# A change to a kernel

A Trainium2 kernel in Tile. Each change is traced through the code before it is run; then its result is given, and at the end why.

## The inputs

From the reference program:

~~~python
D_MODEL = 1024
BATCH = 1
SEQ = 4096
DEPTH = 1
DEC_BATCH = 8
DEC_SEQ = 8
PAST_LEN = 4096
PAGE_SIZE = 128
HEAD_DIM = 64
ATTN_HEADS = D_MODEL // 128
KV_HEADS = max(1, ATTN_HEADS // 4)
Q_PER_KV = ATTN_HEADS // KV_HEADS
ATTN_DIM = ATTN_HEADS * HEAD_DIM
KV_DIM = KV_HEADS * HEAD_DIM
WINDOW = 128
ATTN_BLOCK = WINDOW
MEM_HEADS = 4
MEM_DIM = MEM_HEADS * HEAD_DIM
N_MEM = 256
CONV_DIM = D_MODEL - ATTN_DIM - MEM_DIM
CONV_W = 3
CONV_BUF = CONV_W - 1
MIX_DIM = CONV_DIM + ATTN_DIM + MEM_DIM
IN_DIM = 4 * CONV_DIM + 2 * ATTN_DIM + 2 * KV_DIM + 2 * MEM_DIM
RMS_EPS = 1e-6
kernel_name = "hymba_conv_swa_sink_memxattn_step"
_drawn_inputs = setup_inputs
def setup_inputs(seed: int = 0) -> dict:
    key = jax.random.key(seed)
    ks = jax.random.split(key, 20)
    f32 = jnp.float32
    nrm = lambda k, shp, sc: jax.random.normal(k, shp, f32) * sc
    return {
        "x_prompt": nrm(ks[0], (BATCH, SEQ, D_MODEL), 1.0),
        "x_sample": nrm(ks[1], (DEC_BATCH, DEC_SEQ, D_MODEL), 1.0),
        "mem_prompt": nrm(ks[2], (BATCH, N_MEM, D_MODEL), 1.0),
        "cache_win_k": nrm(ks[3], (DEPTH, DEC_BATCH, WINDOW, KV_HEADS, HEAD_DIM), 1.0),
        "cache_win_v": nrm(ks[4], (DEPTH, DEC_BATCH, WINDOW, KV_HEADS, HEAD_DIM), 1.0),
        "state_conv": nrm(ks[5], (DEPTH, DEC_BATCH, CONV_BUF, CONV_DIM), 1.0),
        "cache_mem_k": nrm(ks[6], (DEPTH, DEC_BATCH, N_MEM, MEM_HEADS, HEAD_DIM), 1.0),
        "cache_mem_v": nrm(ks[7], (DEPTH, DEC_BATCH, N_MEM, MEM_HEADS, HEAD_DIM), 1.0),
        "norm_pre": 1.0 + nrm(ks[8], (DEPTH, D_MODEL), 0.05),
        "norm_post": 1.0 + nrm(ks[9], (DEPTH, D_MODEL), 0.05),
        "norm_mem": 1.0 + nrm(ks[10], (DEPTH, D_MODEL), 0.05),
        "w_in": nrm(ks[11], (DEPTH, D_MODEL, IN_DIM), D_MODEL ** -0.5),
        "conv_w": nrm(ks[12], (DEPTH, CONV_W, CONV_DIM), CONV_W ** -0.5),
        "attn_sinks": nrm(ks[13], (DEPTH, ATTN_HEADS), 0.5),
        "w_mem_kv": nrm(ks[14], (DEPTH, D_MODEL, 2 * MEM_DIM), D_MODEL ** -0.5),
        "w_out": nrm(ks[15], (DEPTH, MIX_DIM, D_MODEL), MIX_DIM ** -0.5),
    }
def setup_inputs(seed=0):
    import zlib
    import numpy as np
    out = dict(_drawn_inputs(seed))
    spreads = {}
    factors = {'attn_sinks': 8.0}
    for name, (base, spread) in spreads.items():
        noise = np.random.default_rng([zlib.crc32(name.encode()), seed]).standard_normal(out[name].shape)
        drawn = base * np.exp(spread * noise) if base else spread * noise
        out[name] = jnp.asarray(drawn.astype(out[name].dtype))
    for name, factor in factors.items():
        out[name] = (out[name] * factor).astype(out[name].dtype)
    return out
~~~

## The kernel

This version passes the check below. Parts that the changes do not touch are left out, as marked.

~~~python
from contextlib import ExitStack
import concourse.bass as bass
import concourse.tile as tile
from concourse import mybir
from concourse.masks import make_identity
from concourse._compat import with_exitstack
F32 = mybir.dt.float32
F32R = mybir.dt.float32r
U8 = mybir.dt.uint8
AF = mybir.ActivationFunctionType
ALU = mybir.AluOpType
AX = mybir.AxisListType
P = 128
D = 1024
KT = D // P
KH = KT // 2
HD = 64
NS = 64
NB = 8
NT = 4096 + NS
HW = 260
NBLK = NT // (2 * HW)
CT = 256
# ... lines 24 to 27 left out
PRODUCTS = (("A11", "B11"), ("A12", "B21"), ("S2", "T2"), ("S3", "T3"), ("S1", "T1"), ("S4", "B22"), ("A22", "T4"))
NP_ = len(PRODUCTS)
PHASES = (((8, 9), (14, 15), (16, 17), (12, 13)), ((0, 1), (2, 3), (4, 5), (6, 7)), ((10, 11), (18, 19), (20, 21)))
PLAIN_BLOCKS = 2
def f(ap):
    return ap.bitcast(F32)
@with_exitstack
def hybrid_layer(ctx: ExitStack, tc: tile.TileContext, a: dict):
    nc = tc.nc
    TE, V, S, G, DMA = nc.tensor, nc.vector, nc.scalar, nc.gpsimd, nc.sync
    const = ctx.enter_context(tc.tile_pool(name="const", bufs=1))
    tiny = ctx.enter_context(tc.tile_pool(name="tiny", bufs=3))
    gpre = const.tile([P, KT], F32, name="gpre")
    DMA.dma_start(gpre, a["gpre"])
# ... lines 42 to 44 left out
    G.memset(mhalf, -0.5)
    gmem = const.tile([P, KT], F32, name="gmem")
    convw = const.tile([P, 2, 3], F32, name="convw")
    zs = const.tile([P, 14, NS], F32, name="zs")
    mix_s = const.tile([P, 8, NS], F32, name="mix_s")
    rowd = [tc.dram_tile([2 * HW], F32, name=f"rowd{b}") for b in range(NBLK)]
    hd = [{o: tc.dram_tile([P, KH, HW], F32, name=f"hd{b}_{o}") for o in ("B12", *(o for _, o in PRODUCTS))}
          for b in range(NBLK)]
# ... lines 53 to 56 left out
    pa = ExitStack()
    wa = pa.enter_context(tc.tile_pool(name="wa", bufs=3 * NP_))
    wb_stack = ExitStack()
    wb = wb_stack.enter_context(tc.tile_pool(name="wb", bufs=NP_, side="right"))
    psa = ExitStack()
    hxp = pa.enter_context(tc.tile_pool(name="hx", bufs=6))
    hp = pa.enter_context(tc.tile_pool(name="hp", bufs=2))
    own = ExitStack()
    def open_phase(ph):
        nonlocal tp, zp, natp, pa2, pa1
        tp = own.enter_context(tc.tile_pool(name=f"t{ph}", bufs=(6, 9, 4)[ph]))
        if ph == 0:
            natp = own.enter_context(tc.tile_pool(name="nat", bufs=2))
        zp = own.enter_context(tc.tile_pool(name=f"z{ph}", bufs=(5, 7, 3)[ph]))
        if ph != 1:
            psa.close()
            pa2 = psa.enter_context(tc.tile_pool(name=f"pa{ph}", bufs=2, space=bass.MemoryType.PSUM))
            if ph == 2:
                pa1 = psa.enter_context(tc.tile_pool(name="pa1", bufs=1, space=bass.MemoryType.PSUM))
    tp = zp = natp = pa2 = pa1 = None
    def accumulator(i, w, name):
        if w == 2:
            return pa2.tile([P, 2, 512], F32, tag="xy"[i % 2], name=name, bufs=2 if pa1 is None else 1)
        return pa1.tile([P, 1, 512], F32, tag="xy"[i % 2], name=name)
    def z_tile(w, name):
        return zp.tile([P, w, 2, HW], F32, tag=f"z{w}", name=name)
    late = []
    def flush():
# ... lines 85 to 92 stand in the diff
        return (wa if qi < 3 else wb).tile([P, 2, 512], F32R, tag="w", name=name)
    def w_raw(pair, o):
        return a["w_in"][pair[int(o[1]) - 1]][:, 512 * (int(o[2]) - 1) : 512 * int(o[2])]
    def w_split(w, raw):
        S.copy(w[:, 0], raw)
        V.tensor_tensor(w[:, 1], raw, f(w[:, 0]), op=ALU.subtract)
    def w_load(ph, qi, o):
        pair = PHASES[ph][qi]
        raw = temp(f"wr{ph}_{qi}{o}")[:, :512]
        DMA.dma_start(raw, w_raw(pair, o) if o[0] == "A" else sd[pair][o])
        return raw
    def w_sums(pair, step, keep):
        t = sums_of.setdefault(pair, {})
        if step == 0:
            for o in ("A21", "A22", "A11", "A12"):
                t[o] = temp(f"ws{pair[0]}{o}")[:, :512]
                DMA.dma_start(t[o], w_raw(pair, o))
        elif step == 1:
            s1 = temp(f"ws{pair[0]}S1")[:, :512]
            V.tensor_tensor(s1, t["A21"], t["A22"], op=ALU.add)
            V.tensor_tensor(t["A22"], s1, t["A11"], op=ALU.subtract)
            keep("S2", t["A22"])
            V.tensor_tensor(t["A21"], t["A11"], t["A21"], op=ALU.subtract)
            keep("S3", t["A21"])
            keep("S1", s1)
        else:
            V.tensor_tensor(t["A12"], t["A12"], t["A22"], op=ALU.subtract)
            keep("S4", t["A12"])
    sums_of = {}
    def to_dram(pair):
        sd[pair] = {}
        def keep(o, t):
            sd[pair][o] = tc.dram_tile([P, 512], F32, name=f"sd{pair[0]}{o}")
            store(sd[pair][o], t)
        return keep
    def x_load(b, o):
        kh, g0 = int(o[1]) - 1, (2 * b + int(o[2]) - 1) * HW
        t = hxp.tile([P, KH, HW], F32, tag="hx", name=f"x{b}{o}")
        g = g0
        while g < g0 + HW:
            src, off, n = (a["xt0"], g, 320) if g < 320 else (a["xt"][(g - 320) // 384], (g - 320) % 384, 384)
            w = min(n - off, g0 + HW - g)
            DMA.dma_start(t[:, :, g - g0 : g - g0 + w], src[:, KH * kh : KH * kh + KH, off : off + w])
            g += w
        return t
# ... lines 138 to 152 stand in the diff
            return
        b, i = divmod(j, 5)
        if i == 0:
# ... lines 156 to 178 stand in the diff
        if o in ("T1", "T2"):
            ops[o] = hxp.tile([P, KH, HW], F32, tag="hx", name=f"x{ph}_{b}{o}")
            x, y = ("B12", "B11") if o == "T1" else ("B22", "T1")
        else:
            x, y = ("B22", "B12") if o == "T3" else ("B21", "T2")
            ops[o] = ops["B12"] if o == "T3" else ops["B21"]
        V.tensor_tensor(ops[o], ops[x], ops[y], op=ALU.subtract)
        if ph == 1:
            store(hd[b][o], ops[o])
    def split(src, name):
        hi = hp.tile([P, KH, HW], F32R, tag="hi", name=f"hi{name}")
        lo = hp.tile([P, KH, HW], F32R, tag="lo", name=f"lo{name}")
        S.copy(hi, src)
        V.tensor_tensor(lo, src, f(hi), op=ALU.subtract)
        return hi, lo
    def product(w, h, bank, first=True, last=True):
        i = 0
        for k in range(KH):
            ks = slice(k * P, (k + 1) * P)
            for l, r in ((w[:, 0, ks], h[0][:, k]), (w[:, 0, ks], h[1][:, k]), (w[:, 1, ks], h[0][:, k])):
                TE.matmul(bank[:, :HW], l, r, start=first and i == 0, stop=last and i == 3 * KH - 1)
                i += 1
    def evict(p, banks, z1, z2):
        c = banks[:, :, :HW]
        h = lambda z, half: z[:, :, half]
        add = lambda dst, other: V.tensor_tensor(dst, c, other, op=ALU.add)
        if p == 0:
            S.copy(h(z2, 1), c)
# ... lines 207 to 221 left out
    def tokens(b):
        return slice(2 * HW * b, 2 * HW * (b + 1))
    def finish_parts(b, z, idx, zsi):
        z = flat(z)
        if b == 0:
            S.copy(zs[:, zsi, :], z[:, :NS])
        if idx == 0 and b == NBLK - 1:
            kl = temp("kl")
            S.copy(kl[:, :P], z[:, 2 * HW - P :])
            store(a["o_kp"], kl[:, :P])
        hi = temp(f"zh{b}_{idx}")[:, : 2 * HW].bitcast(F32R)
        S.copy(hi, z)
        lo = (temp("kl_")[:, : 2 * HW] if idx == 0 else z).bitcast(F32R)
        V.tensor_tensor(lo, z, f(hi), op=ALU.subtract)
        store(f(qd[0, idx, :, tokens(b)]), f(hi))
        store(f(qd[1, idx, :, tokens(b)]), f(lo))
    def finish_v(b, z):
        t = temp(f"v{b}")[:, : 2 * HW]
        S.copy(t, flat(z))
        if b == 0:
            S.copy(zs[:, 5, :], t[:, :NS])
        if b == NBLK - 1:
            store(a["o_vp"], t[:, 2 * HW - P :])
        store(vd[:, tokens(b)], t)
    def finish_gate(b, z, idx, zsi):
        z = flat(z)
        th = temp(f"th{b}_{idx}")[:, : 2 * HW]
        S.activation(th, z, AF.Tanh, scale=0.5)
        V.scalar_tensor_tensor(th, th, 1.0, z, op0=ALU.add, op1=ALU.mult)
        if b == 0:
            S.copy(zs[:, zsi, :], th[:, :NS])
# ... lines 253 to 257 left out
        S.activation(th, zg, AF.Tanh, scale=0.5)
        V.scalar_tensor_tensor(zg, th, 1.0, zg, op0=ALU.add, op1=ALU.mult)
    def finish_conv(b, ct, zc, zh, zg, zb):
# ... lines 261 to 264 left out
        V.scalar_tensor_tensor(zg, zb, 0.5, zg, op0=ALU.mult, op1=ALU.mult)
# ... lines 266 to 278 left out
        if b == NBLK - 1:
            store(a["o_convp"][ct], ub_prev[ct])
        acc = temp(f"cacc{b}_{ct}")[:, :n]
        parts = [(ub, acc[:, ns:n], m, None)]
        if ns:
            parts.append((us, acc[:, :ns].rearrange("p (b t) -> p b t", b=NB), 8, 1))
        for u, dst, w, batched in parts:
            for i in range(3):
                src = u[:, :, i : i + w] if batched else u[:, i : i + w]
                if i == 0:
                    V.tensor_scalar(dst, src, convw[:, ct, 0:1], None, op0=ALU.mult)
                else:
                    V.scalar_tensor_tensor(dst, src, convw[:, ct, i : i + 1], dst, op0=ALU.mult, op1=ALU.add)
        V.tensor_tensor(acc, acc, zg, op=ALU.mult)
        store(md[ct, :, tokens(b)], acc)
        if ns:
            S.copy(mix_s[:, ct, :], acc[:, :ns])
    def finish(ph, b, zz, second):
        jobs = []
        for qi, pair in enumerate(PHASES[ph]):
            z, ct = zz[qi // 2][second][:, qi % 2], pair[second]
            if ct < 8:
                if not second and qi % 2:
                    jobs.append(lambda z=z, c=ct // 4: finish_conv_gate(b, c, z))
                elif second and qi % 2:
                    z1, z2 = zz[qi // 2]
                    zq = z1[:, 0], z2[:, 0], z1[:, 1], z2[:, 1]
                    jobs.append(lambda zq=zq, c=ct // 4: finish_conv(b, c, *zq))
            elif ct == 13:
                jobs.append(lambda z=z: finish_v(b, z))
            elif ct in (8, 9, 14, 15, 16, 17):
                idx, zsi = (ct - 6, ct + 4) if ct < 12 else (ct - 10, ct - 8)
                jobs.append(lambda z=z, idx=idx, zsi=zsi: finish_gate(b, z, idx, zsi))
            else:
                idx, zsi = (0, 4) if ct == 12 else (ct - 9, ct) if ct < 12 else (ct - 15, ct - 18)
                jobs.append(lambda z=z, idx=idx, zsi=zsi: finish_parts(b, z, idx, zsi))
        return jobs
    ws = {}
    hs = {}
    xs = {}
    steps = [(ph, b, p) for ph in range(3) for b in range(0 if ph else PLAIN_BLOCKS, NBLK) for p in range(NP_)]
    open_phase(0)
    def h_load(i):
        if i < len(steps) and steps[i][0] == 2:
            ph, b, p = steps[i]
            o = PRODUCTS[p][1]
            t = hxp.tile([P, KH, HW], F32, tag="hx", name=f"x{ph}_{b}{o}")
            DMA.dma_start(t, hd[b][o])
            xs.setdefault((ph, b), {})[o] = t
    def h_split(i):
        if i < len(steps):
            ph, b, p = steps[i]
            o = PRODUCTS[p][1]
            hs[i] = split(xs[ph, b][o], f"{ph}_{b}{o}")
    def x_of(ph, b, o):
        if ph == 0:
            t = x_load(b, o)
        else:
            t = hxp.tile([P, KH, HW], F32, tag="hx", name=f"x{ph}_{b}{o}")
            DMA.dma_start(t, hd[b][o])
        xs.setdefault((ph, b), {})[o] = t
    def x_gain(b, o):
        gain(xs[0, b][o], o)
    def x_scale(b, o):
        scale(xs[0, b][o], b, o)
    def x_ready(ph, b, o):
        if ph == 0:
            x_gain(b, o)
            x_scale(b, o)
    def next_block(ph, b, p):
        nph, nb = (ph, b + 1) if b + 1 < NBLK else (ph + 1, 0)
        load = lambda o: lambda: x_of(nph, nb, o)
        ready = lambda o: lambda: x_ready(nph, nb, o)
        jobs = []
        if nph < 2:
            jobs += {0: "B11", 3: "B21 B12", 4: "B22"} .get(p, "").split() if ph == 0 else \
                    {0: "B11", 3: "B21", 4: "B12", 5: "B22"}.get(p, "").split()
# ... lines 356 to 362 stand in the diff
            if p == 6:
                jobs.append(lambda: t_sum(nph, nb, "T1"))
        return jobs
    PLAIN = (("A21", "B11", "x"), ("A11", "B11", "y"), ("A22", "B21", "x"), ("A12", "B21", "y"),
# ... lines 367 to 373 stand in the diff
    def first_fill(o, q, raw=None):
        ws[0, q, o] = w_slot(q, f"w0_{q}{o}")
        w_split(ws[0, q, o], raw0.pop((q, o)) if raw is None else raw)
    def first_sums(q, k):
        def again(o):
            t, w = temp(f"wa{q}{o}")[:, :512], ws[0, q, o]
            V.tensor_tensor(t, f(w[:, 0]), f(w[:, 1]), op=ALU.add)
            return t
        if k == 0:
            t21, t22 = again("A21"), again("A22")
            s1 = kept[q, "S1"] = temp(f"wa{q}S1")[:, :512]
            V.tensor_tensor(s1, t21, t22, op=ALU.add)
            t11 = again("A11")
            V.tensor_tensor(t22, s1, t11, op=ALU.subtract)
            V.tensor_tensor(t21, t11, t21, op=ALU.subtract)
            kept[q, "S2"], kept[q, "S3"] = t22, t21
        else:
            t12 = kept[q, "S4"] = again("A12")
            V.tensor_tensor(t12, t12, kept[q, "S2"], op=ALU.subtract)
# ... lines 393 to 436 stand in the diff
                    banks[q // 2, tag] = accumulator("xy".index(tag), 2, f"c0_{b}_{q}_{s}")
                product(ws[0, q, wo_], h0[b, ho], banks[q // 2, tag][:, q % 2], not adds, adds)
# ... lines 439 to 464 stand in the diff
            first_w("A11", q)
# ... lines 466 to 471 stand in the diff
    third = {}
    def third_start():
        keep = right.enter_context(tc.tile_pool(name="memkv", bufs=1, side="right"))
        third["mk"] = keep.tile([P, 2, 4, 256], F32R, name="mk")
        third["mkv"] = keep.tile([P, 2, 512], F32, name="mkv")
        third["pre"] = pre_stack.enter_context(tc.tile_pool(name="pre", bufs=1, side="right"))
        third["mem"] = mem_stack.enter_context(tc.tile_pool(name="mem", bufs=3, side="right"))
        third["ps"] = psa.enter_context(tc.tile_pool(name="psm", bufs=2, space=bass.MemoryType.PSUM))
        DMA.dma_start(gmem, a["gmem"])
    def mem_load(k):
        xm = third["mem"].tile([P, 256], F32, tag="xm", name=f"xm{k}")
        DMA.dma_start(xm, a["memt"][:, k, :])
        wm = third["mem"].tile([P, 512], F32, tag="wm", name=f"wm{k}")
        DMA.dma_start(wm, a["wmem"][:, k, :])
        third[k] = xm, wm
    def mem_row_sums(i):
        m, c = divmod(i, 2)
        t = temp(f"mnat{i}")[:, :512]
        DMA.dma_start(t, a["mem_n"][m * P : (m + 1) * P, 512 * c : 512 * c + 512])
        S.activation(t, t, AF.Square, accum_out=mss[:, i : i + 1])
    def mem_rms():
        V.tensor_tensor(mss[:, 0:4:2], mss[:, 0:4:2], mss[:, 1:4:2], op=ALU.add)
        V.tensor_scalar(mss[:, 0:4:2], mss[:, 0:4:2], 1.0 / D, EPS, op0=ALU.mult, op1=ALU.add)
        G.tensor_tensor(mss[:, 0:4:2], mss[:, 0:4:2], mhalf[:, 0:2], op=ALU.pow)
    def mem_product(k):
        if k == 0:
            third["acc"] = [third["ps"].tile([P, 512], F32, tag="m", name=f"mem_acc{m}") for m in range(2)]
        xm, wm = third.pop(k)
        S.mul(xm, xm, gmem[:, k : k + 1])
        for m in range(2):
            TE.matmul(third["acc"][m], xm[:, m * P : (m + 1) * P], wm, start=k == 0, stop=k == KT - 1)
    def mem_out():
        for m in range(2):
            o = third["mkv"][:, m, :]
            V.tensor_scalar(o, third["acc"][m], mss[:, 2 * m : 2 * m + 1], None, op0=ALU.mult)
            store(a["o_memk"][m * P : (m + 1) * P, :], o[:, 0:256])
            store(a["o_memv"][m * P : (m + 1) * P, :], o[:, 256:512])
    def mem_keys():
# ... lines 510 to 514 left out
        for hh in range(2):
            src = t[hh * 64 : hh * 64 + 64].rearrange("p j m k -> p j (m k)")
            hi = mk[hh * 64 : hh * 64 + 64, 0, hh:4:2, :]
            for half in (hh, 1 - hh):
                r = slice(half * 64, half * 64 + 64)
                S.copy(mk[r, 0, hh:4:2, :], src)
                V.tensor_tensor(mk[r, 1, hh:4:2, :], src, f(hi), op=ALU.subtract)
    def third_jobs(b, p):
        n = NP_ * (b - 1) + p
        jobs = []
        if 0 <= n < KT:
            jobs.append(lambda: mem_load(n))
        if 2 <= n < KT + 2:
            jobs.append(lambda: mem_product(n - 2))
        if n in (3, 5, 7, 9):
            jobs.append(lambda: mem_row_sums((n - 3) // 2))
        if n == 10:
            jobs.append(mem_rms)
        if n == 11:
            jobs.append(mem_out)
        if n == 12:
            jobs.append(mem_keys)
        if n == 13:
            jobs.append(lambda: chunk_load(0))
        return jobs
    sums_at = {(0, 3 + i): pair for i, pair in enumerate(PHASES[1])}
    sums_at |= {(1, 1 + i): pair for i, pair in enumerate(PHASES[2])}
    sums_to = {pair: to_dram(pair) for pair in sums_at.values()}
    def input_projection():
        raws = {}
        for i, (ph, b, p) in enumerate(steps):
            if ph > 0 and b == 0 and p == 0:
# ... lines 547 to 552 stand in the diff
                open_phase(ph)
                if ph == 2:
                    third_start()
            quads = range(len(PHASES[ph]))
            flush()
# ... lines 558 to 571 stand in the diff
                    def load(q=q, o=o, nph=nph):
                        raws[q] = w_load(nph, q, o)
                    def fill(q=q, o=o, nph=nph):
                        ws[nph, q, o] = w_slot(q, f"w{nph}_{q}{o}")
                        w_split(ws[nph, q, o], raws.pop(q))
                    jobs.append(load)
                    pending.setdefault(i + 1, []).append(fill)
            if p == 0:
                zz[b] = [[None, None] for _ in quads[::2]]
            done = 0
            for q in quads:
                w = min(2, len(quads) - q // 2 * 2)
                if q % 2 == 0:
                    if p < 2:
                        zz[b][q // 2][1 - p] = z_tile(w, f"z{ph}_{b}_{q}_{1 - p}")
                    acc = accumulator(i, w, f"c{ph}_{b}_{q}_{p}")
                product(ws[ph, q, PRODUCTS[p][0]], hs[i], acc[:, q % 2])
                if q % 2 == w - 1:
                    evict(p, acc, *zz[b][q // 2])
                upto = len(jobs) * (q + 1) // len(quads)
                for fn in jobs[done:upto]:
# ... lines 593 to 601 stand in the diff
        nonlocal ps, fix, mixp, qp, pp, wor
        own.close()
        mem_stack.close()
        psa.close()
        pa.close()
        ps = ctx.enter_context(tc.tile_pool(name="ps", bufs=1, space=bass.MemoryType.PSUM))
        fix = ctx.enter_context(tc.tile_pool(name="fix", bufs=1))
        mixp = ctx.enter_context(tc.tile_pool(name="mixp", bufs=3))
        qp = att.enter_context(tc.tile_pool(name="qp", bufs=2))
        pp = att.enter_context(tc.tile_pool(name="pp", bufs=2))
        wor = pre_stack.enter_context(tc.tile_pool(name="wor", bufs=3, side="right"))
    ps = fix = mixp = qp = pp = wor = None
    att = ctx.enter_context(ExitStack())
    def psum(tag, name):
        return ps.tile([P, 512], F32, tag=tag, name=name, bufs={"z": 3, "s": 2, "t": 2}.get(tag, 1))
    class Pipe:
        def __init__(self):
            self.waiting, self.new, self.first, self.second, self.third = [], [], [], [], []
        def add(self, pair):
            left, right, both = pair
            self.waiting += [(left, None), (right, both)]
        def start(self):
# ... lines 624 to 626 left out
            for u, both in self.second:
                next(u, None)
                if both is not None:
                    self.third.append(both)
            self.first, self.new = self.new, []
            if self.waiting:
                self.new = [self.waiting.pop(0)]
# ... lines 634 to 637 left out
    def both_values(o, left, right):
        n = len(left)
        for i in range(n):
            for half, steps in enumerate((left, right)):
                v, p = steps[i]
                cs = slice(64 * half, 64 * half + 64)
                TE.matmul(o[cs], v[:, cs], p, start=i == 0, stop=i == n - 1, tile_position=(0, 64 * half))
    class Chunk:
        def __init__(self, c):
            self.c = c
            self.t0 = NS + CT * c
            self.ts = slice(self.t0, self.t0 + CT)
        def load_keys(self):
            c, t0 = self.c, self.t0
            self.kst = (qp if c else third["pre"]).tile([P, 4, P + CT], F32R, tag="k", name=f"kst{c}")
            lo = P if c == 0 else 0
            if c == 0:
                G.memset(f(self.kst[:, :, 0:P]), 0.0)
            for kvh in range(2):
                for half in range(2):
                    G.dma_start(self.kst[half * 64 : half * 64 + 64, 2 * kvh : 2 * kvh + 2, lo:],
                                  qd[:, 0, kvh * 64 : kvh * 64 + 64, t0 - P + lo : t0 + CT].rearrange("a p n -> p a n"))
            self.vT = (qp if c else third["pre"]).tile([P, CT], F32, tag="vT", name=f"vT{c}")
            DMA.dma_start(self.vT, vd[:, self.ts])
        def load_queries(self):
            self.q = (qp if self.c else third["pre"]).tile([P, 12, CT], F32R, tag="q", name=f"q{self.c}")
            for part in range(2):
                for hh in range(2):
                    half = hh if part == 0 else 1 - hh
                    G.dma_start(self.q[half * 64 : half * 64 + 64, hh::2, :],
                                  qd[part, 1:7, hh * 64 : hh * 64 + 64, self.ts].rearrange("j p n -> p j n"))
        def load_mix(self):
            self.mix = mixp.tile([P, KT, CT], F32, tag="mix", name=f"mix{self.c}")
            DMA.dma_start(self.mix, md[:, :, self.ts].rearrange("k p n -> p k n"))
        def values(self, vt_prev):
            self.vts = [vt_prev]
            for i in range(2):
# ... lines 675 to 677 left out
                S.copy(vt, t[:, 0:P])
# ... lines 679 to 691 left out
        def cross_unit(self, h, pts):
            c, nb = self.c, CT // P
# ... lines 694 to 715 left out
        def window_pair(self, i):
            steps = [[], []]
# ... lines 718 to 723 left out
        def window_unit(self, i, kvh, steps):
# ... lines 725 to 759 left out
            if not first:
                pv = pp.tile([P, 512], F32, tag="pv", name=f"wpv{b}_{kvh}", bufs=3)
                G.affine_select(pv.rearrange("p (h q) -> p h q", h=4), p3, pattern=[[0, 4], [-1, P]], compare_op=ALU.is_gt,
                                fill=0.0, base=0, channel_multiplier=1)
# ... lines 764 to 788 left out
    def sample_mem(sp, bh):
        nb = NB // 2
# ... lines 791 to 813 left out
        S.activation(p, s, AF.Exp, bias=nm[:, 0:1], scale=SCALE, accum_out=den[:, 0:1])
# ... lines 815 to 826 left out
        on = sp.tile([P, 256], F32, tag="on", name=f"smon{bh}")
# ... lines 828 to 833 left out
        for j in range(2):
            for hh in range(2):
                r = slice(hh * 64, hh * 64 + 64)
                c0 = (2 * j + hh) * 8
                V.scalar_tensor_tensor(mix_s[r, 2 + j, :].rearrange("p (b t) -> p b t", b=NB)[:, bs], t4[r, j, :, c0 : c0 + 8],
                                       0.5, zs[r, 12 + j, :].rearrange("p (b t) -> p b t", b=NB)[:, bs],
                                       op0=ALU.mult, op1=ALU.mult)
        yield
    def sample_window(sp):
        kc = sp.tile([P, NB, P], F32, name="skc")
        vc = sp.tile([P, NB, P], F32, name="svc")
        DMA.dma_start(kc, a["cwk"])
        DMA.dma_start(vc, a["cwv"])
        msk = sp.tile([P, 4, 192], U8, name="smask")
        neg = sp.tile([P, 4, 192], F32, name="sneg")
        DMA.dma_start(neg, a["smask"])
        scol = sp.tile([P, 2], F32, name="scol")
        DMA.dma_start(scol[:, 0:1], a["sinkcol"])
        qb = sp.tile([P, NB, 64], F32, name="sqw")
        G.memset(qb, 0.0)
        for j in range(4):
            for kvh in range(2):
                r = slice(kvh * 64, kvh * 64 + 64)
                c0 = (kvh * 4 + j) * 8
                G.tensor_copy(qb[r, :, c0 : c0 + 8], zs[r, j, :].rearrange("p (b t) -> p b t", b=NB))
        G.tensor_copy(msk, neg)
        G.memset(neg, NEG)
        V.tensor_scalar(scol[:, 1:2], scol[:, 0:1], -1.0, None, op0=ALU.mult)
# ... lines 862 to 865 left out
        for half in range(2):
            s = psum("s", f"sws{half}")
            s3 = s.rearrange("p (h k) -> p h k", h=2)
            for i in range(2):
                pr = 2 * half + i
# ... lines 871 to 875 left out
            S.copy(sm[:, 2 * half : 2 * half + 2, :], s3[:, :, 0:192])
        V.copy_predicated(sm, msk, neg)
        mx = tiny.tile([P, 4], F32, tag="mx", name="swmx")
        V.tensor_reduce(mx, sm, axis=AX.X, op=ALU.max)
        nm = tiny.tile([P, 4], F32, tag="nm", name="swnm")
        V.tensor_scalar(nm, mx, -SCALE, scol[:, 1:2], op0=ALU.mult, op1=ALU.min)
        es = tiny.tile([P, 4], F32, tag="es", name="swes")
        S.activation(es, nm, AF.Exp, bias=scol[:, 0:1])
        den = tiny.tile([P, 4], F32, tag="den", name="swden")
        for i in range(4):
            S.activation(sm[:, i, :], sm[:, i, :], AF.Exp, bias=nm[:, i : i + 1], scale=SCALE, accum_out=den[:, i : i + 1])
        V.tensor_tensor(den, den, es, op=ALU.add)
        rd = tiny.tile([P, 4], F32, tag="rd", name="swrd")
        V.reciprocal(rd, den)
        for i in range(4):
            V.tensor_scalar(sm[:, i, :], sm[:, i, :], rd[:, i : i + 1], None, op0=ALU.mult)
# ... lines 892 to 895 left out
        transpose_to(ptn.rearrange("p a b -> p (a b)"), [(sm[:, i, P:192], 64) for i in range(4)], "swt1")
        yield
        o = psum("pv", "swo")
        o3 = o.rearrange("p (b c) -> p b c", b=NB)
        for b in range(NB):
            c0 = (b % 2) * 64
            TE.matmul(o3[:, b, :], vc[:, b, :], pt[:, b // 2, c0 : c0 + 64], start=True, stop=False)
            TE.matmul(o3[:, b, :], vn, ptn[:, b // 2, c0 : c0 + 64], start=False, stop=True)
        for j in range(4):
            for kvh in range(2):
                r = slice(kvh * 64, kvh * 64 + 64)
                c0 = (kvh * 4 + j) * 8
# ... lines 908 to 915 stand in the diff
    sink = fix.tile([P, 8], F32, name="sink")
    nsink = fix.tile([P, 8], F32, name="nsink")
    wmask = fix.tile([P, 2, P], U8, name="wmask")
    negs = fix.tile([P, 2, P], F32, name="negs")
    gpost = fix.tile([P, D], F32, name="gpost")
    wo = [fix.tile([P, 2, D], F32R, name=f"wo{k}") for k in range(KT)]
    DMA.dma_start(sink, a["sinks"].partition_broadcast(P))
    wmf = wor.tile([P, 2, P], F32, tag="wr", name="wmf")
    DMA.dma_start(wmf, a["wmask"])
    G.tensor_copy(wmask, wmf)
    V.tensor_scalar(nsink, sink, -1.0, None, op0=ALU.mult)
    G.memset(negs, NEG)
# ... lines 928 to 930 left out
    for c in range(2):
        chunks[c].values(None if c == 0 else chunks[c - 1].vts[2])
        for pair in chunks[c].pairs():
            pipe.add(pair)
# ... lines 935 to 944 left out
    DMA.dma_start(gpost, a["gpost"].partition_broadcast(P))
    G.tensor_scalar(gpost, gpost, float(D) ** 0.5, None, op0=ALU.mult)
    pre_stack.close()
    yp = ctx.enter_context(tc.tile_pool(name="yp", bufs=2, side="right"))
    class Block:
        def __init__(self, b):
            self.b, self.m = b, NS if b == 32 else P
        def load(self):
            b, m = self.b, self.m
            self.xr = yp.tile([P, D], F32, tag="xr", name=f"xr{b}")
            DMA.dma_start(self.xr[:m], a["x_s"] if b == 32 else a["x_p"][b * P : (b + 1) * P, :])
        def split(self):
            b = self.b
            hi = yp.tile([P, KT, P], F32R, tag="mh", name=f"mh{b}")
            if b == 32:
                S.copy(hi[:, :, 0:NS], mix_s)
                V.tensor_tensor(hi[:, :, NS:P], mix_s, f(hi[:, :, 0:NS]), op=ALU.subtract)
                self.hl = [hi]
                return
            src = chunks[b // 2].mix[:, :, (b % 2) * P : (b % 2) * P + P]
            lo = yp.tile([P, KT, P], F32R, tag="ml", name=f"ml{b}")
            S.copy(hi, src)
            V.tensor_tensor(lo, src, f(hi), op=ALU.subtract)
            self.hl = [hi, lo]
        def run(self, last, start):
            b, m = self.b, self.m
            yn = yp.tile([P, D], F32, tag="yn", name=f"yn{b}", bufs=1)
            dst = a["o_ys"] if b == 32 else a["o_yp"][b * P : (b + 1) * P, :]
            st = tiny.tile([P, 4], F32, tag="ms", name=f"yst{b}")
            parts = [(0, 512), (512, 768), (768, D)] if last else [(0, 512), (512, D)]
            for p, (c0, c1) in enumerate(parts):
# ... lines 976 to 983 left out
                if m < P:
                    S.copy(yn[:m, c0:c1], acc[m : 2 * m])
                    V.tensor_tensor(acc[:m], acc[:m], yn[:m, c0:c1], op=ALU.add)
                end = last and p == 2
                if not end:
                    V.tensor_tensor(yn[:m, c0:c1], acc[:m], gpost[:m, c0:c1], op=ALU.mult)
                S.activation((psum("t", "sq") if end else acc)[:m, : c1 - c0], acc[:m], AF.Square, accum_out=st[:m, p : p + 1])
# ... lines 991 to 1014 left out
        for pair in chunks[c].pairs():
# ... lines 1016 to 1034 left out
        for _ in range(2):
# ... lines 1036 to 1042 left out
    for _ in window_parts:
# ... lines 1044 to 1051 left out
def _layout(np, i):
    x_p = i["x_prompt"][0]
    x_s = i["x_sample"].reshape(64, 1024)
# ... lines 1055 to 1069 left out
    pair = [np.concatenate([64 * j + cat(64), 64 * (j + 4) + cat(64)]) for j in range(4)]
# ... lines 1071 to 1074 left out
    rows = np.concatenate([cat(256), 768 + cat(256)] + [256 + q for q in pair])
# ... lines 1076 to 1094 left out
    row = np.arange(128)
    b2, t = row // 64, row % 8
    bad = np.ones((128, 4, 192), np.float32)
    for pr in range(4):
        bad[:, pr, :128] = np.arange(128)[None, :] <= t[:, None]
        nb, nt = np.arange(64) // 8, np.arange(64) % 8
# ... lines 1101 to 1115 left out
    for name, shape in _OUTS.items():
# ... lines 1117 to 1138 left out
~~~

## The check

Each version is built for the chip and then run in the instruction-level simulator with its race detector on. The run must end, and the outputs must be finite and agree with the reference within bounds. A version can fail by a data race, a semaphore race, a deadlock, NaN or inf, wrong values, a read of memory that it has not written, or a refusal by the build. The simulator fills memory that was never written with NaN and refuses most reads of bytes that still belong to an earlier tile. Tile gives a tile its slot at its first write; tiles of one tag take their slots in the order in which the code first writes them, while other ready work may be reordered; a deadlock over slots is found when the kernel is built.

## Change 1, to the kernel above

~~~diff
--- before.py
+++ after.py
@@ -85,8 +85,9 @@
         for fn in late:
             fn()
         late.clear()
+    store_queue = [G]
     def store(dst, src):
-        late.append(lambda: DMA.dma_start(dst, src))
+        late.append(lambda: store_queue[0].dma_start(dst, src))
     def temp(name):
         return tp.tile([P, 2 + 2 * HW], F32, tag="t", name=name)
     def w_slot(qi, name):
@@ -138,15 +139,16 @@
     RG = 104
     rows = []
     nat, sq = {}, [0]
+    row_loads, row_spreads = [], {}
     def row_load(j):
         if j < 5 * NBLK:
             g = RG * j - NS
             t = nat[j] = natp.tile([P, D], F32, tag="nat", name=f"nat{j}")
             if g < 0:
-                S.dma_start(t[:NS], a["x_s"])
-                S.dma_start(t[NS:RG], a["x_p"][: RG - NS, :])
+                DMA.dma_start(t[:NS], a["x_s"])
+                DMA.dma_start(t[NS:RG], a["x_p"][: RG - NS, :])
             else:
-                S.dma_start(t[:RG], a["x_p"][g : g + RG, :])
+                DMA.dma_start(t[:RG], a["x_p"][g : g + RG, :])
     def row_step():
         j = sq[0]
         if j == 5 * NBLK:
@@ -156,23 +158,37 @@
             nat["r"] = tiny.tile([P, 8], F32, tag="r", name=f"r{b}", bufs=2)
         r, t = nat["r"], nat.pop(j)
         S.activation(t[:RG], t[:RG], AF.Square, accum_out=r[:RG, i : i + 1])
-        row_load(j + 2)
+        row_loads.append(j + 2)
         sq[0] += 1
         if i == 4:
             G.tensor_scalar(r[:RG, 0:5], r[:RG, 0:5], 1.0 / D, EPS, op0=ALU.mult, op1=ALU.add)
             G.tensor_tensor(r[:RG, 0:5], r[:RG, 0:5], mhalf[:RG, 0:5], op=ALU.pow)
             G.dma_start(rowd[b].rearrange("(i p) -> p i", p=RG), r[:RG, 0:5])
+            row_spreads[b] = 2
+    def row_queue():
+        for j in row_loads:
+            row_load(j)
+        row_loads.clear()
+        for b in [b for b, n in row_spreads.items() if n == 1]:
             rows.append(natp.tile([P, 2 * HW], F32, tag="rb", name=f"rb{b}"))
-            G.dma_start(rows[b], rowd[b].partition_broadcast(P))
+            DMA.dma_start(rows[b], rowd[b].partition_broadcast(P))
+        for b in list(row_spreads):
+            row_spreads[b] -= 1
+            if row_spreads[b] == 0:
+                del row_spreads[b]
+    def gain_of(o, k):
+        kk = KH * (int(o[1]) - 1) + k
+        return gpre[:, kk : kk + 1]
     def gain(x, o):
         for k in range(KH):
-            kk = KH * (int(o[1]) - 1) + k
-            S.mul(x[:, k], x[:, k], gpre[:, kk : kk + 1])
-    def by_rows(dst, src, b, half):
-        rb = rows[b][:, HW * half : HW * half + HW].unsqueeze(1).to_broadcast(list(dst.shape))
-        V.tensor_tensor(dst, src, rb, op=ALU.mult)
+            S.mul(x[:, k], x[:, k], gain_of(o, k))
     def scale(x, b, o):
-        by_rows(x, x, b, int(o[2]) - 1)
+        rb = rows[b][:, HW * (int(o[2]) - 1) : HW * int(o[2])]
+        if b == 0:
+            for k in range(KH):
+                V.scalar_tensor_tensor(x[:, k], x[:, k], gain_of(o, k), rb, op0=ALU.mult, op1=ALU.mult)
+        else:
+            V.tensor_tensor(x, x, rb.unsqueeze(1).to_broadcast([P, KH, HW]), op=ALU.mult)
         store(hd[b][o], x)
     def t_sum(ph, b, o):
         ops = xs[ph, b]
@@ -356,7 +372,7 @@
             jobs = [load(o) for o in jobs]
         if p < 3:
             jobs.append(lambda: t_sum(ph, b, f"T{p + 2}"))
-        if ph == 0 and p < 5:
+        if ph == 0 and (1 <= p < 6 or (b, p) == (PLAIN_BLOCKS, 0)):
             jobs.append(row_step)
         if nph < 2:
             jobs += [ready(o) for o in {4: "B11", 5: "B21 B12", 6: "B22"}.get(p, "").split()]
@@ -367,7 +383,15 @@
              ("A21", "B12", "x"), ("A11", "B12", "y"), ("A22", "B22", "x"), ("A12", "B22", "y"))
     raw0, zz, pending, h0, kept = {}, {}, {}, {}, {}
     def x_split(b, o):
-        h0[b, o] = split(xs[0, b][o], f"0_{b}{o}")
+        x = xs[0, b][o]
+        if b > 0:
+            h0[b, o] = split(x, f"0_{b}{o}")
+            return
+        h0[b, o] = hi, lo = [hp.tile([P, KH, HW], F32R, tag=n, name=f"{n}0_{b}{o}") for n in ("hi", "lo")]
+        for k in range(KH):
+            g = gain_of(o, k)
+            S.mul(hi[:, k], x[:, k], g)
+            V.scalar_tensor_tensor(lo[:, k], x[:, k], g, f(hi[:, k]), op0=ALU.mult, op1=ALU.subtract)
     def first_w(o, *qs):
         for q in qs or range(4):
             raw0[q, o] = w_load(0, q, o)
@@ -393,44 +417,56 @@
     def first_fills(q, *os):
         for o in os:
             first_fill(o, q, kept[q, o])
-    def first_rows():
-        for q in range(2):
-            for z in zz[0][q]:
-                by_rows(z[:, :, 0], z[:, :, 0], 0, 0)
+    def z_rows(b, row):
+        def one(z):
+            z = z.rearrange("p a b n -> p a (b n)")
+            V.tensor_tensor(z, z, rows[b].unsqueeze(1).to_broadcast([P, 2, 2 * HW]), op=ALU.mult)
+        return [lambda z=zz[b][q][row]: one(z) for q in range(2)]
     def plain_jobs(b, s):
-        load = lambda b, *os: [lambda o=o: x_of(0, b, o) for o in os]
         gains = lambda b, *os: [lambda o=o: x_gain(b, o) for o in os]
         scales = lambda b, *os: [lambda o=o: x_scale(b, o) for o in os]
         parts = lambda b, o: [lambda: x_split(b, o)]
         fill = lambda o: [lambda q=q: first_fill(o, q) for q in range(4)]
         sums = lambda q, k: [lambda: first_sums(q, k)]
         fills = lambda q, *os: [lambda o=o: first_fills(q, o) for o in os]
+        done = lambda b, row: finish(0, b, zz[b], row)
         row = [row_step]
         return {
-            (0, 0): [*fill("A11"), *gains(0, "B21"), lambda: first_w("A22"), *parts(0, "B21")],
-            (0, 1): [*fill("A22"), *row, lambda: first_w("A12"), *load(0, "B12"), *row],
-            (0, 2): [*fill("A12"), *row, *load(0, "B22"), *gains(0, "B12")],
-            (0, 3): [*parts(0, "B12"), *row, *row],
-            (0, 4): [*sums(0, 0), *gains(0, "B22"), *row, *fills(0, "S2"), *load(1, "B11", "B21"), *fills(0, "S3")],
-            (0, 5): [*parts(0, "B22"), *row, *sums(0, 1), *fills(0, "S1"), *row, *fills(0, "S4"), *sums(1, 0)],
-            (0, 6): [*row, *gains(1, "B11"), *fills(1, "S2", "S3"), *row, *scales(0, "B11", "B21"), *sums(1, 1),
-                     *fills(1, "S1")],
-            (0, 7): [*parts(1, "B11"), lambda: first_rows(), *scales(0, "B12", "B22"), *load(1, "B12"), *gains(1, "B21"),
-                     *fills(1, "S4")],
-            (1, 0): [*load(1, "B22"), *row, *sums(2, 0)],
-            (1, 1): [*parts(1, "B21"), *gains(1, "B12"), *row, *fills(2, "S2", "S3"), *sums(2, 1), *fills(2, "S1")],
-            (1, 2): [*scales(1, "B12", "B11"), *row, *fills(2, "S4"), *gains(1, "B22")],
-            (1, 3): [*parts(1, "B12"), *row, *scales(1, "B21"), *load(2, "B11"), *row, *sums(3, 0)],
-            (1, 4): [*scales(1, "B22"), *load(2, "B21"), *row, *fills(3, "S2", "S3")],
-            (1, 5): [*parts(1, "B22"), *load(2, "B12"), *gains(2, "B11"), *row, *sums(3, 1), *fills(3, "S1")],
-            (1, 6): [*load(2, "B22"), *gains(2, "B21"), *scales(2, "B11"), *row, *scales(2, "B21"), *gains(2, "B12")],
-            (1, 7): [lambda: h_split(0), *scales(2, "B12"), lambda: t_sum(0, 2, "T1"), *row, *fills(3, "S4")],
-        }[b, s]
+            (0, 0): lambda: [*fill("A11"), *parts(0, "B21")],
+            (0, 1): lambda: fill("A22"),
+            (0, 2): lambda: [*fill("A12"), *parts(0, "B12"), *row],
+            (0, 3): lambda: [*sums(0, 0), *row, *sums(0, 1), *fills(0, "S2"), *row],
+            (0, 4): lambda: [*parts(0, "B22"), *fills(0, "S3", "S1"), *row, *fills(0, "S4"), *row],
+            (0, 5): lambda: [*sums(1, 0), *gains(1, "B11"), *sums(1, 1), *fills(1, "S2"), *row, *fills(1, "S3")],
+            (0, 6): lambda: [*parts(1, "B11"), *fills(1, "S1", "S4"), *row, *sums(2, 0), *gains(1, "B21")],
+            (0, 7): lambda: [*sums(2, 1), *fills(2, "S2", "S3", "S1"), *row, *fills(2, "S4")],
+            (1, 0): lambda: [*parts(1, "B21"), *scales(0, "B11", "B21"), *row, *z_rows(0, 1), *row],
+            (1, 1): lambda: [*z_rows(0, 0), *done(0, 1), *row, *row],
+            (1, 2): lambda: [*scales(0, "B12", "B22"), *done(0, 0), *row, *gains(1, "B12"), *row],
+            (1, 3): lambda: [*parts(1, "B12"), *sums(3, 0), *gains(1, "B22"), *row],
+            (1, 4): lambda: [*sums(3, 1), *fills(3, "S2"), *scales(1, "B11"), *row, *scales(1, "B21"), *fills(3, "S3")],
+            (1, 5): lambda: [*parts(1, "B22"), *gains(2, "B11"), *fills(3, "S1"), *row, *fills(3, "S4"), *gains(2, "B21")],
+            (1, 6): lambda: [*scales(1, "B12", "B22"), *row, *scales(2, "B11", "B21")],
+            (1, 7): lambda: [lambda: h_split(0), *gains(2, "B12"), *scales(2, "B12"), lambda: t_sum(0, 2, "T1"), *row,
+                             *gains(2, "B22"), *scales(2, "B22"), *z_rows(1, 1)],
+        }[b, s]()
+    def plain_loads(b, s):
+        for o in {(0, 0): ["A22"], (0, 1): ["A12"]}.get((b, s), ()):
+            first_w(o)
+        if (b, s) == (0, 0):
+            row_load(0)
+            row_load(1)
+        row_queue()
+        for nb, o in {(0, 1): [(0, "B12")], (0, 2): [(0, "B22")], (0, 4): [(1, "B11")], (0, 5): [(1, "B21")],
+                      (1, 2): [(1, "B12"), (1, "B22")], (1, 4): [(2, "B11"), (2, "B21")],
+                      (1, 6): [(2, "B12"), (2, "B22")]}.get((b, s), ()):
+            x_of(0, nb, o)
     def plain_block(b):
         banks, zz[b] = {}, [[None, None], [None, None]]
         for s, (wo_, ho, tag) in enumerate(PLAIN):
             flush()
-            jobs, done, adds = [*plain_jobs(b, s), *pending.pop((b, s), ())], 0, s % 4 > 1
+            plain_loads(b, s)
+            jobs, done, adds = plain_jobs(b, s), 0, s % 4 > 1
             row, half = 1 - s % 2, s // 4
             for q in range(4):
                 if q % 2 == 0 and not adds:
@@ -439,26 +475,19 @@
                 if adds and q % 2:
                     if half == 0:
                         zz[b][q // 2][row] = z_tile(2, f"z0_{b}_{q}_{row}")
-                    z, c = zz[b][q // 2][row][:, :, half], banks[q // 2, tag][:, :, :HW]
-                    if b == half:
-                        S.copy(z, c)
-                    else:
-                        by_rows(z, c, b, half)
+                    S.copy(zz[b][q // 2][row][:, :, half], banks[q // 2, tag][:, :, :HW])
                 upto = len(jobs) * (q + 1) // 4
                 for fn in jobs[done:upto]:
                     fn()
                 done = upto
-            if s >= 6:
-                at = (b, 7) if s == 6 else (1, 0) if b == 0 else 0
-                pending.setdefault(at, []).extend(finish(0, b, zz[b], row))
+    in_order = ExitStack()
+    in_order.enter_context(tc.manual_schedule(engines={mybir.EngineType.PE, mybir.EngineType.DVE, mybir.EngineType.SP,
+                                                       mybir.EngineType.Activation, mybir.EngineType.Pool}))
     x_of(0, 0, "B11")
     first_w("A21")
     first_w("A11", 0, 1)
     x_of(0, 0, "B21")
-    x_gain(0, "B11")
     x_split(0, "B11")
-    row_load(0)
-    row_load(1)
     for q in range(4):
         first_fill("A21", q)
         if q > 1:
@@ -466,6 +495,8 @@
     DMA.dma_start(convw, a["convw"])
     for b in range(PLAIN_BLOCKS):
         plain_block(b)
+    pending[0] = [*z_rows(1, 0), *finish(0, 1, zz[1], 1)]
+    pending[1] = finish(0, 1, zz[1], 0)
     right = ctx.enter_context(ExitStack())
     pre_stack, mem_stack = ExitStack(), ExitStack()
     mss = const.tile([P, 4], F32, name="mss")
@@ -547,6 +578,8 @@
                 for fn in pending.pop(i, ()):
                     fn()
                 flush()
+                in_order.close()
+                store_queue[0] = DMA
                 own.close()
                 if ph == 2:
                     wb_stack.close()
@@ -558,14 +591,14 @@
             h_load(i + 3)
             h_split(i + 1)
             jobs = list(pending.pop(i, ()))
-            if i == 0:
-                jobs += [lambda: x_ready(0, b, "B22")]
+            if ph == 0:
+                row_queue()
             if ph < 2:
-                jobs += next_block(ph, b, p)
+                jobs = [*next_block(ph, b, p), *jobs]
             if ph == 2:
                 jobs += third_jobs(b, p)
-            if (ph, b) in sums_at and p in (2, 4, 5):
-                jobs.append(lambda pair=sums_at[ph, b], k=(2, 4, 5).index(p): w_sums(pair, k, sums_to[pair]))
+            if (ph, b) in sums_at and p in (2, 3, 4):
+                jobs.append(lambda pair=sums_at[ph, b], k=p - 2: w_sums(pair, k, sums_to[pair]))
             if i > 0 and steps[i - 1][0] < 2 and steps[i - 1][1] == NBLK - 1:
                 nph, o = steps[i - 1][0] + 1, PRODUCTS[steps[i - 1][2]][0]
                 for q in range(len(PHASES[nph])):
@@ -593,9 +626,13 @@
                     fn()
                 done = upto
             if p >= 5:
-                pending.setdefault(i + 1, []).extend(finish(ph, b, zz[b], p - 5))
-        for fn in pending.pop(len(steps)):
-            fn()
+                ends = finish(ph, b, zz[b], p - 5)
+                now = 2 if ph == 0 and b < NBLK - 1 else len(ends)
+                pending.setdefault(i + 1, []).extend(ends[:now])
+                pending.setdefault(i + 2, []).extend(ends[now:])
+        for i in sorted(pending):
+            for fn in pending[i]:
+                fn()
         flush()
     chunks = {}
     def open_attention():
@@ -908,8 +945,8 @@
                 V.scalar_tensor_tensor(mix_s[r, 4 + j, :].rearrange("p (b t) -> p b t", b=NB), o3[r, :, c0 : c0 + 8], 0.5,
                                        zs[r, 6 + j, :].rearrange("p (b t) -> p b t", b=NB), op0=ALU.mult, op1=ALU.mult)
         DMA.dma_start(a["o_kn"], zs[:, 4:6, :])
-        DMA.dma_start(a["o_kc"], a["cwk_nat"])
-        DMA.dma_start(a["o_vc"], a["cwv_nat"])
+        tc.keep_in_program_order(DMA.dma_start(a["o_kc"], a["cwk_nat"]))
+        tc.keep_in_program_order(DMA.dma_start(a["o_vc"], a["cwv_nat"]))
         yield
     input_projection()
     open_attention()
~~~

### Trace

1. Hunks in order.
 - `store` now issues from `store_queue[0]`, G at first.
 - Row loads move from S to SP and are deferred through `row_loads` and `row_spreads` (tags `nat` and `rb`, 2 slots each).
 - `scale` for block 0 folds in the gain; `x_split` for block 0 does the same (tags `hi`, `lo`).
 - `row_step` timing in phase 0 shifts.
 - `z_rows` replaces `first_rows` and the scaled evictions (tag `z2`, 5 slots).
 - `plain_jobs` is rescheduled; `plain_loads` is new (tags `t`, 6 slots, and `hx`, 6 slots).
 - `tc.manual_schedule` over PE, DVE, SP, Activation and Pool opens before the first `x_of`; it closes at the first `p == 0` step of a later phase.
 - The `pending` entries, the `w_sums` steps and the deferral of finish jobs change.
 - Two output copies get `keep_in_program_order`.

2. Row statistics: is `rows[b]` loaded before it is read? Block 0 takes five `row_step` calls: one in (0,2), two in (0,3), two in (0,4). The last sets `row_spreads[0] = 2`. `row_queue` at (0,5) lowers it to 1, and at (0,6) `n == 1` loads `rows[0]`. The first reader is `scales(0, "B11", "B21")` at (1,0). Block 1 has steps in (0,5), (0,6), (0,7) and two in (1,0); its load falls at (1,2) and `scales(1, "B11")` at (1,4). Block 2 finishes at (1,3), loads at (1,5) and is scaled at (1,6). Its `rb` slot is that of block 0, whose last reader is `scales(0, "B12", "B22")` at (1,2). Closed.

3. Arithmetic of block 0. `x_split` makes hi = x·g and lo = x·g − hi while x stays raw. Later `scale` writes x·g·row for block 0, so `hd[0]` holds the same normalised value as before. Blocks 1 and up get `gains` and then `scales`. The row factor reaches z through `z_rows`, over both halves: `z.rearrange("p a b n -> p a (b n)")` is [P, 2, 520], matching `rows[b]` broadcast to `[P, 2, 2 * HW]`. The two output columns of a block are each multiplied by their own row value. Operands are SBUF tiles starting at partition 0, and the scalar is a [P, 1] fp32 column, which VectorE accepts. Closed.

4. `hx`, 6 slots. Block 0 takes four, and B11 and B21 of block 1 take the other two at (0,4) and (0,5). B12 and B22 of block 1 at (1,2) need block 0's B11 and B21. Those are scaled at (1,0) and stored at the flush that opens (1,1), on G. SP can wait for that, since nothing G needs there is a later SP load. Closed by the flush preceding `plain_loads`.

5. `t`, 6 slots. `first_w("A21")` and two A11 loads fill them; the other A11 loads take slots that fills free. At (0,0) `first_w("A22")` comes before the A11 fills, so SP waits for A11's q=0 fill. That fill reads a raw tile already loaded, so ACT and DVE can run it. The suspected cycle is absent there.

6. Weight slots. `w_slot` gives q = 0, 1, 2 the pool `wa`, one tag `"w"`, with `bufs=3 * NP_` = 21 slots; q = 3 takes `wb` with 7. First-writes in `wa`, in the code's new order:
 - the loop before block 0: A21 ×3, total 3;
 - (0,0) A11 ×3, total 6; (0,1) A22 ×3, total 9; (0,2) A12 ×3, total 12;
 - (0,3) and (0,4): S2, S3, S1, S4 of q=0, total 16;
 - (0,5) S2, S3 of q=1, total 18; (0,6) S1, S4 of q=1, total 20;
 - (0,7) `*fills(2, "S2", "S3", "S1")`: S2 is the 21st, S3 the 22nd, S1 the 23rd; then S4 is the 24th.

7. Who can free a slot for the 22nd? A11, A12, A22 and the sums are all in `PRODUCTS`, and phase 0's `product(ws[ph, q, PRODUCTS[p][0]], ...)` reads them from block 2 on. Only A21 lies outside `PRODUCTS`. Its readers are `again("A21")` in `first_sums(q, 0)` and `PLAIN`, which names it in `("A21", "B11", "x")` and in `("A21", "B12", "x")`, index 4. `plain_block` runs for b = 0 and 1. The last read of q=0's A21 is therefore the PE product at (1,4). The slot for S3 of q=2, first written at (0,7), is free only after PE has passed (1,4).

8. Can PE reach (1,4) while that write waits? The first write is `S.copy(w[:, 0], raw)` in `w_split`, on ACT. Before the change the same fill stood at (1,1), also ahead of (1,4), but other ready ACT work could go past it. Now ACT is in the engine set of `tc.manual_schedule`, entered through a stack named `in_order`, which closes only when phase 1 opens. If ACT keeps program order, everything ACT has after this copy is held.

9. What ACT holds. The (0,7) jobs number six: sums, S2, S3, S1, row, S4. `upto` for q = 0..3 is 1, 3, 4, 6, so S3 is issued right after the q=1 product and eviction. Still behind it on ACT are the q=3 eviction of (0,7), `S.copy(zz[b][q // 2][row][:, :, half], ...)`, and the `parts(1, "B21")` copy into hi at (1,0).

10. What PE needs. Tag `y` of `pa2` has 2 slots in phase 0. Step (1,1), `("A11", "B11", "y")`, takes two y banks; the second, at q=2, needs the bank of (0,7)'s q=2,3, whose eviction is held on ACT. Even past that, (1,2), `("A22", "B21", "x")`, reads `h0[1, "B21"]`, whose hi is written by the held copy. PE products are in order too, so (1,4) is not reached.

11. The cycle: ACT's copy for S3 of q=2 waits for A21 of q=0 to be released; that release waits for the PE product at (1,4); PE stops at (1,1) for a bank that only a later ACT copy empties. No DMA or other engine releases any part. The other `"w"` pool does not close this way: q=3's eighth tile, S4 at (1,5), follows A21's last product at (1,4).

12. A correction check on the count: could a `wa` slot be returned earlier? `first_sums` takes `temp` tiles, not `w` tiles, and reads the A operands without ending their life, since `ws[0, q, o]` is read again in phase 0. The total stays at 24 wanted against 21, with three A21 tiles as the only returns, all at (1,4).

13. Remaining places. `z2`: block 0 takes 4 of 5 slots, and block 1's second tile at (1,2) needs one freed by `done(0, 1)` at (1,1), whose stores flush at the start of (1,2); no cycle. The `w_sums` steps at p = 2, 3, 4 stay in order 0, 1, 2. The final `for i in sorted(pending)` drains every leftover list. G may issue plain DMAs from SBUF to DRAM. Closed.

14. Weighing. The finding rests on printed counts: 21 slots, the 22nd tile written at (0,7), its only release at (1,4), ACT in program order. It is met on every schedule that honours that order, and no other fault precedes it. What `manual_schedule` enforces is inferred from its arguments and the name `in_order`. The forecast is a slot deadlock found when the kernel is built.

Verdict before the run: it deadlocks (chance of passing: 7 in 100).

### Result

The version deadlocked.

~~~text
DeadlockException: Deadlock detected!
Tile nat9_839 (needed by I-840, InstDMACopy from kernel.py::151) is waiting for a slot of tag 'nat' of pool 'nat' (bufs=2); all of that tag's slots are held by nat7_692, nat8_771.
Tile w0_2S3_804 (needed by I-805, InstTensorCopy from kernel.py::98) is waiting for a slot of tag 'w' of pool 'wa' (bufs=21); all of that tag's slots are held by w0_0A11_246, w0_0A12_393, w0_0A21_203, w0_0A22_329, w0_0S1_574, w0_0S2_525, w0_0S3_571, w0_0S4_603, w0_1A11_261, w0_1A12_410, w0_1A21_206, w0_1A22_344, w0_1S1_725, w0_1S2_672, w0_1S3_689, w0_1S4_728, w0_2A11_277, w0_2A12_413, w0_2A21_209, w0_2A22_360, w0_2S2_801.
Tile c0_1_2_1_951 (needed by I-952, InstMatmult from kernel.py::215) is waiting for a slot of tag 'y' of pool 'pa0' (bufs=2); all of that tag's slots are held by c0_0_2_5_659, c0_1_0_1_916.
If the tiles on a line above must be live at the same time, raise bufs= for their tag or give some of them another tag.
  line 1155, in kernel: with _tile.TileContext(nc) as tc:
~~~

## Trying a fix

Step 11 found it: w0_2S3 is the 22nd tile of `wa` (bufs=21), and c0_1_2_1 and nat9 wait behind it. Same slip in `z2`: at `i == 0` the q=3 eviction, the sixth tile of five slots, precedes block 1's second gate on ACT.

~~~diff
--- before.py
+++ after.py
@@ -439,12 +439,13 @@
             (0, 4): lambda: [*parts(0, "B22"), *fills(0, "S3", "S1"), *row, *fills(0, "S4"), *row],
             (0, 5): lambda: [*sums(1, 0), *gains(1, "B11"), *sums(1, 1), *fills(1, "S2"), *row, *fills(1, "S3")],
-            (0, 6): lambda: [*parts(1, "B11"), *fills(1, "S1", "S4"), *row, *sums(2, 0), *gains(1, "B21")],
-            (0, 7): lambda: [*sums(2, 1), *fills(2, "S2", "S3", "S1"), *row, *fills(2, "S4")],
+            (0, 6): lambda: [*parts(1, "B11"), *fills(1, "S1", "S4"), *row, *sums(3, 0), *gains(1, "B21")],
+            (0, 7): lambda: [*sums(3, 1), *fills(3, "S2", "S3", "S1"), *row],
             (1, 0): lambda: [*parts(1, "B21"), *scales(0, "B11", "B21"), *row, *z_rows(0, 1), *row],
             (1, 1): lambda: [*z_rows(0, 0), *done(0, 1), *row, *row],
             (1, 2): lambda: [*scales(0, "B12", "B22"), *done(0, 0), *row, *gains(1, "B12"), *row],
-            (1, 3): lambda: [*parts(1, "B12"), *sums(3, 0), *gains(1, "B22"), *row],
-            (1, 4): lambda: [*sums(3, 1), *fills(3, "S2"), *scales(1, "B11"), *row, *scales(1, "B21"), *fills(3, "S3")],
-            (1, 5): lambda: [*parts(1, "B22"), *gains(2, "B11"), *fills(3, "S1"), *row, *fills(3, "S4"), *gains(2, "B21")],
+            (1, 3): lambda: [*parts(1, "B12"), *sums(2, 0), *gains(1, "B22"), *row],
+            (1, 4): lambda: [*sums(2, 1), *fills(2, "S2"), *scales(1, "B11"), *row, *scales(1, "B21"), *fills(2, "S3")],
+            (1, 5): lambda: [*parts(1, "B22"), *gains(2, "B11"), *fills(2, "S1"), *row, *fills(2, "S4"), *fills(3, "S4"),
+                             *gains(2, "B21")],
             (1, 6): lambda: [*scales(1, "B12", "B22"), *row, *scales(2, "B11", "B21")],
             (1, 7): lambda: [lambda: h_split(0), *gains(2, "B12"), *scales(2, "B12"), lambda: t_sum(0, 2, "T1"), *row,
@@ -496,5 +497,5 @@
     for b in range(PLAIN_BLOCKS):
         plain_block(b)
-    pending[0] = [*z_rows(1, 0), *finish(0, 1, zz[1], 1)]
+    pending[0] = [*finish(0, 1, zz[1], 1), *z_rows(1, 0)]
     pending[1] = finish(0, 1, zz[1], 0)
     right = ctx.enter_context(ExitStack())
~~~

`wa` now holds 20 tiles until (1,4). There S2 takes the 21st slot and S3 follows all A21 products. `wb` holds seven until S4 at (1,5). The held S4 temp plus five finish temps at (1,2) fill all six `t` slots exactly, if a gate takes one. At `i == 0` six jobs precede the last eviction, enough to free one `z2` tile. Left-out lines and later phases, never reached so far, are the main risk. Chance of passing: 72 in 100.

The patched version passed the check.

The pass confirms that the new placing of the fills cures the build deadlock for the check; the patched version was not run on a chip. The pinned order stays, while q=2's sums and fills come later and q=3's S4 temp is held longer. The `z2` reordering was not tested alone, so that fault is not proven. The `t` count rests on a gate taking one temp, as `finish_gate` does. Some fills might also go into `pending`, since phase 0 first reads S3 at its fourth product.

## Why change 1 failed

A first write waits for a free slot, and on an engine that keeps program order everything behind it waits too; the read that frees the slot must not depend on that work. The section on the check says that a slot is given at first write. The result bears out that ACT keeps program order. Before the change no `manual_schedule` held the engines, so likely other ready ACT work, such as the copy of `parts(1, "B12")`, could be moved past the waiting fill.

On a chip. The build stops while the instructions are being ordered, so no program exists and nothing reaches a chip.

The trace in hindsight. The forecast was right. Steps 6 to 11 decided it, and they hold; the return at (1,4) is read from the code. Steps 8 and 14 inferred from the arguments and the name `in_order` that `manual_schedule` holds ACT to program order, and the result fits that. Step 8's remark that ACT work could go past the fill in the earlier kernel is borne out by that kernel's pass, since its fill too stood ahead of (1,4). Step 13 follows `z2` only through block 1 and leaves out block 2's first tiles, so its "Closed" claims more than it checks; the patched version reorders `pending[0]` for them, but no run tested the old order by itself.

To carry over. When a change pins engines to program order, count each tag's first writes against its slots, and check that the last read freeing a slot does not depend on work queued behind the waiting write on the same engine.
